# A change to a kernel

A Trainium2 kernel in raw Bass. Each change is traced through the code before it is run; then its result is given, and at the end why.

## The inputs

From the reference program:

~~~python
D_MODEL = 2048
BATCH = 1
SEQ = 256
DEPTH = 2
PLE_DIM = 256
POOL_EXPAND = 2
E_POOL = POOL_EXPAND * D_MODEL
POOL_WINDOWS = (2, 4, 8, 16)
N_POOL_GROUPS = len(POOL_WINDOWS)
G_POOL = E_POOL // N_POOL_GROUPS
N_HEADS = D_MODEL // 128
Q_RANK = 512
KV_RANK = 512
NOPE_DIM = 128
ROPE_DIM = 64
V_DIM = 128
QK_DIM = NOPE_DIM + ROPE_DIM
E_MLA = N_HEADS * V_DIM
ROPE_THETA = 10000.0
Q_BLOCK = 128
SM_SCALE = QK_DIM ** -0.5
NEG_INF = -1e30
EPS = 1e-6
N_POOL_LAYERS = (DEPTH + 1) // 2
N_MLA_LAYERS = DEPTH // 2
MLA_IN_DIM = Q_RANK + KV_RANK + ROPE_DIM + E_MLA
DEPTH_2 = 1
MEM_LEN = 256
HEAD_DIM = 64
A_WIDTH = 3 * D_MODEL // 8
A_HEADS = A_WIDTH // HEAD_DIM
A_PATTERNS = ((128, 1), (512, 4), (2048, 16))
B_WIDTH = D_MODEL // 4
B_HEADS = B_WIDTH // HEAD_DIM
BLOCK_Q = 128
C_HEADS = 4
C_VW = 3 * D_MODEL // 8
C_DV = C_VW // C_HEADS
C_DK = C_DV // 2
C_KW = C_HEADS * C_DK
C_GATE_RANK = 16
C_GATE_TAU = 16.0
C_CHUNK = 64
MIX_WIDTH = A_WIDTH + B_WIDTH + C_VW
def setup_inputs(seed=0):
    out = dict(first_inputs(seed))
    for name, value in second_inputs(seed + 1).items():
        if name != "x":
            out[name + "_2"] = value
    return out
def setup_inputs(seed=0):
    import zlib
    import numpy as np
    out = dict(_drawn_inputs(seed))
    spreads = {}
    factors = {'pool_scale': 2.949,
     'mla_q_norm': 4.87,
     'mla_kv_norm': 3.716,
     'ple_norm': 8.0,
     'mem_norm_2': 8.0,
     'f_bias_2': 64.0,
     'c_gate_b_2': 7.554,
     'c_norm_2': 5.779,
     'norm_cross_2': 8.0,
     'conv_b_2': 38.233,
     'norm_ffn_2': 8.0}
    for name, (base, spread) in spreads.items():
        noise = np.random.default_rng([zlib.crc32(name.encode()), seed]).standard_normal(out[name].shape)
        drawn = base * np.exp(spread * noise) if base else spread * noise
        out[name] = __import__('jax').numpy.asarray(drawn.astype(out[name].dtype))
    for name, factor in factors.items():
        out[name] = (out[name] * factor).astype(out[name].dtype)
    return out
~~~

## The kernel

This version passes the check below. Parts that the changes do not touch are left out, as marked.

~~~python
import math
from collections import defaultdict, namedtuple
from contextlib import ExitStack, contextmanager
import numpy as np
import concourse.bass as bass
from concourse import mybir
F32, F32R, I32 = mybir.dt.float32, mybir.dt.float32r, mybir.dt.int32
ACT = mybir.ActivationFunctionType
ALU = mybir.AluOpType
AXX = mybir.AxisListType.X
D = 2048
T = 256
KT = D // 128
NCH = D // 512
EPS = 1e-6
# ... lines 16 to 19 left out
NOPE, ROPE, VD = 128, 64, 128
A_W, B_W, C_KW, C_VW = 768, 512, 384, 768
A_H, B_H, C_H, C_DK, C_DV = 12, 8, 4, 96, 192
# ... lines 23 to 31 left out
D_FF = 5504
FKT = D_FF // 128
# ... lines 34 to 40 left out
RAW, RING, LEAD = 8, 4, 3
# ... lines 42 to 51 left out
GAIN_TILES = {"pre0": 16, "pre1": 16, "ple0": 16, "ple1": 16, "pool_scale": 32, "q_norm": 4, "kv_norm": 4, "mix": 16,
              "cross": 16, "ffn": 16, "mem": 16, "conv_b": 43, "conv_w0": 43, "conv_w1": 43, "conv_w2": 43}
GAIN = {name: sum(list(GAIN_TILES.values())[:k]) for k, name in enumerate(GAIN_TILES)}
# ... lines 55 to 65 left out
def shape_constants():
    s, t = np.arange(128)[:, None], np.arange(256)[None, :]
    ident = np.eye(128, dtype=np.float32)
# ... lines 69 to 101 left out
class Tally:
    def __init__(self):
        self.n, self.reg, self.per = defaultdict(int), None, {}
    def at(self, name, k=0):
        v = self.n.get(name, 0) + k
        return self.reg * self.per[name] + v if self.reg is not None and self.per.get(name) else v
    def add(self, name, k=1):
        self.n[name] = self.n.get(name, 0) + k
    @contextmanager
    def loop(self, reg, turns, **per):
        begin = dict(self.n)
        self.reg, self.per = reg, per
        yield
        got = {k: v - begin.get(k, 0) for k, v in self.n.items() if v != begin.get(k, 0)}
        assert got == {k: v for k, v in per.items() if v}, f"loop counts {got}, said {per}"
        for k, v in got.items():
            self.n[k] = begin.get(k, 0) + turns * v
        self.reg, self.per = None, {}
def units_of(nkt, width=512):
    if nkt == FKT:
        return [(2 * u, 2 * u + 1) for u in range(19)] + [(k,) for k in range(38, 43)]
    per = 1024 // width if width < 256 else 2
    return [tuple(range(k, min(k + per, nkt))) for k in range(0, nkt, per)]
def build(nc, a, out):
# ... lines 126 to 128 left out
    def S(name):
        if name not in sems:
            sems[name] = ctx.enter_context(nc.semaphore(name))
        return sems[name]
    base = (nc.sbuf_base + 63) // 64 * 64
    limit = nc.sbuf_usable_end
    def at(name, off, shape, dt=F32):
        size = int(np.prod(shape[1:])) * 4
        assert base + off + size <= limit, (name, base + off + size - limit)
        return nc.alloc_sbuf_tensor_at(name, shape, dt, offset=base + off)[:]
# ... lines 139 to 144 left out
    w_hi = fixed("w_hi", [128, RING, 1024], F32R)
    w_lo = fixed("w_lo", [128, RING, 1024], F32R)
    h = fixed("h", [128, 2, D])
    ident = fixed("identity", [128, 128])
    gain = fixed("gain_columns", [128, 512])[:, 0:GAIN_COLS]
    causal = fixed("causal_mask", [128, 256])
    junk = fixed("junk", [128, 512])
    sums = fixed("square_sums", [128, 16, 2, 4])
    ms = fixed("mean_square", [128, 16, 2])
    rt = fixed("root", [128, 16, 2])
    rstd = fixed("rstd", [128, 16, 2])
# ... lines 156 to 158 left out
    def arena(name, off, shape, dt=F32):
        return at(name, A0 + off, shape, dt)
    xhl = arena("x_hi_lo", 0, [128, KT, 2, T], F32R)
    xh, xl = xhl[:, :, 0, :], xhl[:, :, 1, :]
# ... lines 163 to 176 left out
    part = arena("lo_part", 118784, [128, 4, T])
# ... lines 178 to 213 left out
    LG_ = [arena(f"logits{j}", 7680 * j + 5632, [128, 512]) for j in range(4)]
# ... lines 215 to 251 left out
    ge = [arena(f"gla_decay{n}", o, [96, C_H, T]) for n, o in enumerate((8192, 26624))]
    gqs = [arena(f"gla_q_decayed{n}", o, [96, C_H, T]) for n, o in enumerate((12288, 32768))]
    gks = [arena(f"gla_k_decayed{n}", o, [96, C_H, T]) for n, o in enumerate((16384, 36864))]
    gat = arena("gla_attn", 20480, [128, 3, C_H, 128])
    oc = arena("gla_out", 40960, [128, 2, C_H, C_DV])
    osq = arena("gla_squares", 32768, [128, 2, C_H, C_DV])
    cst = arena("gla_stats", 47104, [128, 3, 8])
# ... lines 259 to 267 stand in the diff
    fout = arena("final_out", 8192, [128, 2, D])
    ps = ctx.enter_context(nc.psum_tensor("ps", [128, 8, 512], F32))[:]
    def MM(s, tt):
        return ps[:, 2 * s + tt, :]
    def TB(b):
        return ps[:, 4 + b, :]
    def hi_half(n):
        return ps[:, 4 * n:4 * n + 4, 0:T]
    def lo_half(n):
        return ps[:, 4 * n:4 * n + 4, T:2 * T]
# ... lines 278 to 297 left out
    def products(eng, linear, more=0):
        eng.wait_ge(S("w_used"), UNITS_END[linear] + RING + more)
    def evacuated(eng, linear):
        for back in (2, 1):
            c = CHUNKS_END[linear] - back
            eng.wait_ge(S(f"mm_free{c % 2}"), c // 2 + 2)
    def gate_columns_out(eng):
        for n in (CHUNKS_END["ckv"], CHUNKS_END["ckv"] + 1):
            eng.wait_ge(S(f"mm_free{n % 2}"), n // 2 + 2)
    def chunk_out(eng, linear, c, of=4):
        n = CHUNKS_END[linear] - of + c
        eng.wait_ge(S(f"mm_free{n % 2}"), n // 2 + 2)
    def banks_read(eng, t):
        for b in range(4):
            eng.wait_ge(S(f"t_free{b}"), (t.n["bank"] - b + 3) // 4 + 1)
# ... lines 313 to 317 left out
    MLA = Attention("mla", HEADS, NOPE, VD, 128)
# ... lines 319 to 322 left out
        before = None
        for part in parts:
# ... lines 325 to 339 left out
    def _(sp):
        t = Tally()
        def unit(src, kts, width):
# ... lines 343 to 347 left out
            dst = raw[:, slot, 0:n].rearrange("p (k n) -> p k n", n=width)
            sp.dma_start(dst, src).then_inc(S(f"raw_full{slot}"), 16)
            t.add("unit")
        def chunk(w, nkt, col, width=512):
            for kts in units_of(nkt, width):
                unit(w[:, kts[0]:kts[-1] + 1, bass.ds(col, width)], kts, width)
# ... lines 354 to 366 left out
        for n, kts in enumerate(units_of(KT)):
# ... lines 368 to 377 left out
        with sp.Fori(0, 2) as g, t.loop(g, 2, unit=32):
            for c in range(2):
                chunk(w_pout, 32, g * 1024 + c * 512)
        def columns(w, col=0):
# ... lines 382 to 393 left out
        with sp.Fori(0, 2) as g, t.loop(g, 2, unit=8):
# ... lines 395 to 400 left out
        for col, width in Z_FIRST:
            chunk(w_in2, KT, col, width)
        with sp.Fori(0, 2) as g, t.loop(g, 2, unit=16):
            for c in range(2):
                chunk(w_in2, KT, g * 2 * ZW + (c + 4) * ZW, ZW)
        for col, width in Z_LAST:
# ... lines 407 to 423 left out
        with sp.Fori(0, 10) as g, t.loop(g, 10, unit=16):
# ... lines 425 to 431 left out
        for n in range(4):
            tt, cols = n // 2, slice(n % 2 * 1024, n % 2 * 1024 + 1024)
# ... lines 434 to 437 left out
    def _(pe):
        t = Tally()
        pe.sem_inc(S("w_used"), RING)
# ... lines 441 to 446 left out
        def to_bank(src, f0, tiles=2):
            b = take_bank()
            for k in range(tiles):
                for tt in range(2):
                    f = f0 + k * 128
                    last = pe.transpose(TB(b)[:, k * 256 + tt * 128:k * 256 + tt * 128 + 128], src[:, tt, f:f + 128], ident)
            last.then_inc(S("t_full"), 1)
        def xpose(src, nkt, ready=None):
# ... lines 455 to 458 left out
        def last_banks(n):
            total = t.n["bank"]
            def ready(k):
                if k % 2 == 0:
                    g = total - n + k // 2
                    pe.wait_ge(S(f"t_free{g % 4}"), g // 4 + 2)
            return ready
        def chunk(xhi, xlo, nkt, width=512, ready=None):
            s = t.n.get("chunk", 0) % 2
            pe.wait_ge(S(f"mm_free{s}"), t.at(f"set{s}", 1))
            units = units_of(nkt, width)
            for kts in units:
                slot = t.n.get("unit", 0) % RING
                pe.wait_ge(S("w_lo"), t.at("unit", RAW + 1))
                for n, k in enumerate(kts):
                    if ready:
                        ready(k)
                    wh = w_hi[:, slot, n * width:(n + 1) * width]
                    wl = w_lo[:, slot, n * width:(n + 1) * width]
                    for tt in range(2):
                        tok = slice(tt * 128, tt * 128 + 128)
                        dst = MM(s, tt)[:, 0:width]
                        pe.matmul(dst, xhi[:, k, tok], wh, start=k == 0, stop=False)
                        pe.matmul(dst, xhi[:, k, tok], wl, start=False, stop=False)
                        last = pe.matmul(dst, xlo[:, k, tok], wh, start=False, stop=k == nkt - 1)
                last.then_inc(S("w_used"), 1)
                t.add("unit")
            t.add("chunk")
            t.add(f"set{s}")
            return s
        def feature_chunk(xs, nkt, banks, width=512, ready=None):
            s = t.n.get("chunk", 0) % 2
            pe.wait_ge(S(f"mm_free{s}"), t.at(f"set{s}", 1))
            for kts in units_of(nkt, width):
                slot = t.n.get("unit", 0) % RING
                pe.wait_ge(S("w_lo"), t.at("unit", RAW + 1))
                for n, k in enumerate(kts):
                    if ready:
                        ready(k)
                    for j in range(width // 128):
                        cols = slice(n * width + j * 128, n * width + j * 128 + 128)
                        bank = ps[:, 4 * banks + j, :]
                        pe.matmul(bank, w_hi[:, slot, cols], xs[:, k].rearrange("p s n -> p (s n)"),
                                  start=k == 0, stop=False, skip_group_check=True)
                        last = pe.matmul(bank[:, 0:T], w_lo[:, slot, cols], xs[:, k, 0, :],
                                         start=False, stop=k == nkt - 1, skip_group_check=True)
                last.then_inc(S("w_used"), 1)
                t.add("unit")
# ... lines 507 to 513 stand in the diff
                    source_ready(g)
                to_bank(src, g * 256)
            def ready(k):
                if k % 2 == 0:
                    if k // 2 + 3 < KT // 2:
                        turn(k // 2 + 3)
                    n = first + k // 2
                    pe.wait_ge(S(f"t_free{n % 4}"), n // 4 + 2)
            for g in range(3):
# ... lines 523 to 529 stand in the diff
                chunk(xh, xl, KT)
        def columns(xhi=xh, xlo=xl, nkt=KT, turns=2, ready=None, width=512):
            with pe.Fori(0, turns) as g, t.loop(g, turns, unit=2 * len(units_of(nkt)), chunk=2, set0=1, set1=1):
                for c in range(2):
                    chunk(xhi, xlo, nkt, width, ready if c == 0 else None)
        def split_ready(name, before=0):
            return lambda k: pe.wait_ge(S(name), before + k // 2 + 1) if k % 2 == 0 else None
        ready = split_ready("x_split")
# ... lines 538 to 562 left out
        for c in (-2, -1):
            n = CHUNKS_END["pool"] + c
            pe.wait_ge(S(f"mm_free{n % 2}"), n // 2 + 2)
        pe.wait_ge(S("ident_in"), 16)
        ready_ple = split_ready("p_split")
        columns(yh, yl, 32, ready=lambda k: pe.wait_ge(S("y_lo"), Y_PIECES.index(k) + 1) if k in Y_PIECES else None)
# ... lines 569 to 578 left out
        for tt in range(2):
            last = pe.transpose(TB(b)[0:64, tt * 128:tt * 128 + 128], kpe[:, tt, :], ident)
        last.then_inc(S("t_full"), 1)
# ... lines 582 to 590 left out
        with pe.Fori(0, 2) as g, t.loop(g, 2, unit=8, chunk=4, set0=2, set1=2):
# ... lines 592 to 600 left out
        def attention(parts, chunks):
            def scores(j, head):
# ... lines 603 to 612 left out
                for q, (c0, nk) in enumerate(((0, at.keys0), (at.keys0, 256))):
                    dst, tok = ps[:, s, c0:c0 + nk], slice(q * 128, q * 128 + 128)
# ... lines 615 to 669 left out
        chunk(xh, xl, KT, ready=split_ready("mem_split"))
# ... lines 671 to 685 left out
        for tt in range(2):
# ... lines 687 to 690 left out
        for tt in range(2):
# ... lines 692 to 697 left out
        pe.matmul(TB(b)[0:B_H, 128:256], lf8[:, 1, :], trio[:, 0:128], start=False, stop=True).then_inc(S("t_full"), 1)
        chunk(xh, xl, KT, ZW)
        columns(turns=2, width=ZW)
        for _, width in Z_LAST:
            chunk(xh, xl, KT, width)
        attention([DILATED, FORGETTING], "z")
        for hd in range(C_H):
# ... lines 705 to 709 left out
            last.then_inc(S("t_full"), 1)
# ... lines 711 to 722 left out
        for tt in range(2):
# ... lines 724 to 727 left out
            last.then_inc(S("t_full"), 1)
        for lv in range(8):
# ... lines 730 to 732 left out
            for tt in range(2 if lv else 1):
# ... lines 734 to 738 left out
                last.then_inc(S("t_full"), 1)
# ... lines 740 to 747 left out
        linear(mix, lambda g: pe.wait_ge(S("mix_ready"), 1) if g == (A_W + B_W) // 256 else None,
               lambda: pe.wait_ge(S("gla_out_read"), 1))
        first_chunk(h, lambda g: chunk_out(pe, "out2", g // 2))
        evacuated(pe, "cq")
        attention([CROSS], "cq")
        xpose(cot, 4)
# ... lines 754 to 783 stand in the diff
            chunk(fyh, fyl, FKT, ready=None if c else y_ready)
        assert t.n["unit"] == TOTAL_UNITS and t.n["chunk"] == CHUNKS_END["down"], t.n
    @block.scalar
    def _(act):
        t = Tally()
        def hi(k):
            for _ in range(k):
                u = t.n.get("unit", 0)
                if t.reg is not None or u < TOTAL_UNITS:
                    slot = u % RAW
                    full = 16 * (u // RAW + 1)
                    act.wait_ge(S(f"raw_full{slot}"), t.reg * (t.per["unit"] * 16 // RAW) + full if t.reg is not None else full)
                    act.wait_ge(S("w_used"), t.at("unit", 1))
                    act.activation(w_hi[:, u % RING, :], raw[:, slot, :], ACT.Copy).then_inc(S("w_hi"), 1)
                t.add("unit")
        def chunk(units):
            hi(units)
            s = t.n.get("chunk", 0) % 2
            t.add("chunk")
            act.wait_ge(S("w_used"), t.at("unit", RING - LEAD))
            return s
        def skip(units):
            hi(units)
            t.add("chunk")
        def xpose_hi(dst, nkt, g0=None):
            for g in range(nkt // 2):
                act.wait_ge(S("t_full"), t.at("bank", 1))
# ... lines 811 to 813 left out
                else:
                    for k in range(2):
                        last = act.activation(dst[:, 2 * g + k, :], bank[:, k * 256:k * 256 + 256], ACT.Copy,
                                              scale=gain[:, g0 + 2 * g + k:g0 + 2 * g + k + 1])
                last.then_inc(S("x_hi"), 1)
                t.add("bank")
        def square(src, dst, scale=1.0, width=512):
            if t.n.get("junk"):
                act.wait_ge(S("junk_written"), t.at("junk"))
            act.activation(junk[:, 0:width], src, ACT.Square, scale=scale, accum_out=dst).then_inc(S("junk_written"), 1)
            t.add("junk")
        def first_chunk(g0=None, src=None, slot=None, between=None, features=None):
            for g in range(KT // 2):
                if features is None:
                    xpose_hi(xh[:, 2 * g:2 * g + 2, :], 2, None if g0 is None else g0 + 2 * g)
                else:
                    split_hi(xh, features, g, g0)
                hi(1)
                if between:
                    between(g)
                if src is not None:
                    c, tt = g // 2, g % 2
                    square(src[:, tt, c * 512:(c + 1) * 512], sums[:, slot, tt, c:c + 1])
            if src is not None:
                act.wait_ge(S("junk_written"), t.at("junk"))
                act.sem_inc(S(f"sums{slot}"), 1)
                root(slot)
            s = t.n["chunk"] % 2
# ... lines 842 to 852 stand in the diff
            last.then_inc(S(f"mm_free{s}"), 1)
        def from_bank(dst, src, *more):
            b = t.n["bank"] % 4
            act.wait_ge(S("t_full"), t.at("bank", 1))
            last = act.activation(dst, TB(b)[src], ACT.Copy)
            if more:
                last = act.activation(more[0], TB(b)[src], ACT.Copy, scale=more[1])
            last.then_inc(S(f"t_free{b}"), 1)
# ... lines 861 to 864 left out
            last.then_inc(S("x_hi"), 1)
        act.dma_start(gain, a["gain_columns"]).then_inc(S("gains_in"), 16)
        act.wait_ge(S("gains_in"), 16)
        for g in range(KT // 2):
            if 2 * g in X_PIECES:
                act.wait_ge(S(f"x_in{X_PIECES.index(2 * g)}"), 16)
# ... lines 871 to 883 stand in the diff
        def gate_silu(g, c):
            act.wait_ge(S("gate_in"), 2 * g + c + 1)
            act.activation(sg[:, 4 * c:4 * c + 4, :], gin, ACT.Silu).then_inc(S("gate_silu"), 1)
        def y_hi(n):
            k = slice(Y_PIECES[n], Y_PIECES[n + 1])
            act.activation(yh[:, k, :], y32[:, k, :], ACT.Copy).then_inc(S("y_hi"), 1)
        for g in range(WB):
# ... lines 891 to 893 left out
            if g == 0:
                hi(6)
                act.wait_ge(S("x_mean_square"), 1)
                act.activation(rrow, rrow, ACT.Sqrt).then_inc(S("x_root"), 1)
# ... lines 898 to 919 left out
        act.wait_ge(S("w_used"), RING + UNITS_END["pool"] - 8)
# ... lines 921 to 949 left out
        def split_p(n):
            act.wait_ge(S(f"ple_in{n}"), 16)
            act.activation(ph, pfeat, ACT.Copy).then_inc(S("x_hi"), 1)
# ... lines 953 to 964 left out
        for tt in range(2):
            last = latent(s, tt, 0, MIN_W, 0, 4, 0)
        last.then_inc(S(f"mm_free{s}"), 1)
        s = chunk(8)
        more = Q_RANK - MIN_W
        for tt in range(2):
            latent(s, tt, 0, more, MIN_W, 4, 1)
            last = latent(s, tt, more, MIN_W, Q_RANK, 5, 0)
        last.then_inc(S(f"mm_free{s}"), 1)
        s = chunk(8)
        more = Q_RANK + KV_RANK - 2 * MIN_W
        for tt in range(2):
# ... lines 977 to 979 left out
        last.then_inc(S(f"mm_free{s}"), 1)
        for c in range(4):
            if c == 1:
                root(4)
                root(5)
            if c == 2:
                hi(2)
                from_bank(kpt[0:64], (slice(0, 64), slice(0, 256)))
# ... lines 988 to 995 stand in the diff
                xpose_hi(klh, 4, GAIN["kv_norm"])
        with act.Fori(0, 2) as g, t.loop(g, 2, unit=8, chunk=4):
            for c in range(4):
                read_out(chunk(2), lambda tt: kv[:, tt, bass.ds(g * 2048 + c * 512, 512)], scale=5)
        def attention(parts):
            def step(j, head):
# ... lines 1002 to 1006 left out
                if head(0):
# ... lines 1008 to 1011 left out
                    act.activation(QK[s][0:at.d], TB(s)[0:at.d, :].rearrange("p (m n) -> p m n", m=2), ACT.Copy).then_inc(S("at_TE"), 1)
# ... lines 1013 to 1048 left out
        act.activation(la, la, ACT.Exp, scale=-1.0).then_inc(S("gate_exp"), 1)
# ... lines 1050 to 1054 left out
        with act.Fori(0, 2) as g, t.loop(g, 2, unit=16, chunk=2):
            for c in range(2):
                z_out(chunk(8), g * 2 * ZW + (c + 4) * ZW, ZW)
        for col, width in Z_LAST:
# ... lines 1059 to 1061 left out
        for hd in range(C_H):
            act.wait_ge(S("t_full"), t.at("bank", 1))
            b = t.n["bank"] % 4
            act.activation(gq[:, hd, :], TB(b)[0:C_DK, 0:256], ACT.Copy, scale=C_DK ** -0.5)
            act.activation(gk[:, hd, :], TB(b)[0:C_DK, 256:512], ACT.Copy).then_inc(S(f"t_free{b}"), 1)
# ... lines 1067 to 1074 left out
        for tt in range(2):
# ... lines 1076 to 1078 left out
        def gla_norm(g):
# ... lines 1080 to 1083 left out
            if g == 1:
                act.wait_ge(S("gla_ms"), 1)
                act.activation(cst[:, 1, :], cst[:, 0, :], ACT.Sqrt).then_inc(S("gla_root"), 1)
        act.wait_ge(S("gla_o"), 1)
        first_chunk(between=gla_norm)
        for c in range(1, NCH):
            skip(8)
        products(act, "out2")
        read_out(first_chunk(GAIN["cross"], h, 10), lambda tt: cqt[:, tt, :], scale=10)
        attention([CROSS])
        heads_done(act, "end")
        xpose_hi(xh, 4)
# ... lines 1096 to 1114 stand in the diff
                square(h[:, tt, c * 512:(c + 1) * 512], sums[:, 12, tt, c:c + 1])
        def y_hi(n):
            k = slice(8 * n, min(8 * n + 8, FKT))
            act.wait_ge(S("y_pairs"), 2 * n + 2 if n < 4 else 11)
            act.activation(fyh[:, k, :], fy[:, k, :], ACT.Copy).then_inc(S("fy_hi"), 1)
# ... lines 1120 to 1137 stand in the diff
        act.wait_ge(S("junk_written"), t.at("junk"))
        act.sem_inc(S("sums12"), 1)
        root(12)
    @block.vector
    def _(dve):
        t = Tally()
        dve.sem_inc(S("w_lo"), RAW)
# ... lines 1145 to 1150 stand in the diff
            ins.then_inc(S("dve_chain"), 1)
            t.add("chain")
            dve.wait_ge(S("dve_chain"), t.at("chain"))
        def lo(k):
            for _ in range(k):
                u = t.n.get("unit", 0)
                if t.reg is not None or u < TOTAL_UNITS:
                    dve.wait_ge(S("w_hi"), t.at("unit", 1))
                    dve.tensor_tensor(w_lo[:, u % RING, :], raw[:, u % RAW, :], w_hi[:, u % RING, :].bitcast(F32), ALU.subtract)\
                       .then_inc(S("w_lo"), 1)
                t.add("unit")
        def chunk(units):
            lo(units)
            s = t.n.get("chunk", 0) % 2
            t.add("chunk")
            dve.wait_ge(S("w_used"), t.at("unit", RING - LEAD))
            return s
        def skip(units):
            lo(units)
            t.add("chunk")
        def xpose_lo(dst, hi_part, nkt, g0=None):
            for g in range(nkt // 2):
                dve.wait_ge(S("x_hi"), t.at("xh", 1))
# ... lines 1174 to 1183 left out
                last.then_inc(S(f"t_free{b}"), 1)
                t.add("bank")
                t.add("xh")
        def first_chunk(g0=None, slot=None, between=None, features=None, sem=None):
            for g in range(KT // 2):
                k = slice(2 * g, 2 * g + 2)
                if features is None:
                    xpose_lo(xl[:, k, :], xh[:, k, :], 2, None if g0 is None else g0 + 2 * g)
                else:
                    split_lo(xl, xh, features, g, g0, sem)
                lo(1)
                if between:
                    between(g)
            if slot is not None:
                norm(slot)
            s = t.n["chunk"] % 2
            t.add("chunk")
# ... lines 1201 to 1211 stand in the diff
            inverse(slot)
        def split_lo(dst, hi_part, src, g, g0, sem):
            dve.wait_ge(S("x_hi"), t.at("xh", 1))
            for k in range(2 * g, 2 * g + 2):
                last = dve.scalar_tensor_tensor(dst[:, k, :], src[:, k, :], gain[:, g0 + k:g0 + k + 1], hi_part[:, k, :].bitcast(F32),
                                                ALU.mult, ALU.subtract)
            last.then_inc(S(sem), 1)
            t.add("xh")
        def step(ins):
            ins.then_inc(S("dve_chain"), 1)
            t.add("chain")
        def stepped():
            dve.wait_ge(S("dve_chain"), t.at("chain"))
# ... lines 1225 to 1234 left out
        for tt in range(2):
# ... lines 1236 to 1242 left out
        link(dve.scalar_tensor_tensor(ang, turns_, -(2 * math.pi - 6.28125), ang, ALU.mult, ALU.add))
        link(dve.tensor_scalar(red, ang, math.pi / 2, math.pi, ALU.add, ALU.is_gt))
        link(dve.tensor_scalar(red, red, -2 * math.pi, math.pi / 2, ALU.mult, ALU.add))
        link(dve.tensor_tensor(red, red, ang, ALU.add))
        dve.tensor_scalar(red, red, PI, -PI, ALU.min, ALU.max).then_inc(S("rope_reduced"), 1)
        dve.tensor_scalar(ang, ang, PI, -PI, ALU.min, ALU.max).then_inc(S("rope_reduced"), 1)
# ... lines 1249 to 1258 stand in the diff
            w = WINDOWS[g]
            sw = wsum[g % 2]
            step(dve.tensor_tensor(sw[:, :, PAD:PAD + w - 1], sw[:, :, PAD:PAD + w - 1],
                                   edge[:, g, 0:w - 1].unsqueeze(1).broadcast_to([128, 4, w - 1]), ALU.mult))
            stepped()
            dve.scalar_tensor_tensor(sw[:, :, PAD:], sw[:, :, PAD:], 1.0 / w, uw[:, :, PAD:], ALU.mult, ALU.subtract).then_inc(S("pooled"), 1)
        def pooled_lo(g, c):
# ... lines 1266 to 1270 left out
            dve.sem_inc(S("pooled_lo"), 1)
# ... lines 1272 to 1287 left out
        def y_out(g, c):
            for j in range(4):
                f = 4 * c + j
                n = GAIN["pool_scale"] + 8 * g + f
                last = dve.scalar_tensor_tensor(y32[:, 8 * g + f, :], mixd[:, j, :], gain[:, n:n + 1], sg[:, f, :], ALU.mult, ALU.mult)
            last.then_inc(S("y_done"), 1)
            dve.wait_ge(S("y_done"), 2 * g + c + 1)
        def y_lo(n):
            k = slice(Y_PIECES[n], Y_PIECES[n + 1])
            dve.wait_ge(S("y_hi"), n + 1)
            dve.tensor_tensor(yl[:, k, :], y32[:, k, :], yh[:, k, :].bitcast(F32), ALU.subtract).then_inc(S("y_lo"), 1)
# ... lines 1299 to 1301 left out
        for g in range(WB):
# ... lines 1303 to 1307 left out
            if g == 0:
                lo(5)
                dve.wait_ge(S("x_sum_row"), 1)
                dve.tensor_scalar(rrow, ps[:, 0, 0:T], 1.0 / D, EPS, ALU.mult, ALU.add).then_inc(S("x_mean_square"), 1)
                dve.wait_ge(S("x_mean_square"), 1)
                dve.sem_inc(S("x_sum_read"), 1)
# ... lines 1314 to 1365 left out
        def layer_end(n, slot, mixer):
# ... lines 1367 to 1369 left out
            def update(c):
                cols = slice(c * 512, c * 512 + 512)
# ... lines 1372 to 1449 left out
        for tt in range(2):
# ... lines 1451 to 1457 left out
        def attention(parts):
            def logits(j, head):
                s, (at, hd) = slot(j, 1), head(1)
                dve.wait_ge(S("at_S"), t.at("at", j))
                scale = (NOPE + ROPE if at is MLA else at.d) ** -0.5
                for q, (c0, nk) in enumerate(((0, at.keys0), (at.keys0, 256))):
                    src, dst = ps[:, s, c0:c0 + nk], LG_[s][:, c0:c0 + nk]
# ... lines 1465 to 1473 left out
            def output(j, head):
# ... lines 1475 to 1477 left out
                for q in range(2):
                    src, scale = ps[:, s, q * at.dv:q * at.dv + at.dv], prc[:, s, q:q + 1]
# ... lines 1480 to 1482 left out
                    else:
                        dst, col = {"a": (mix, 0), "b": (mix, A_W), "cross": (cot, 0)}[at.name]
# ... lines 1485 to 1517 left out
        for tt in range(2):
# ... lines 1519 to 1544 left out
        def attn_part(tt, lv, first=False):
            dve.wait_ge(S("t_full"), t.at("bank", 1))
            b = t.n["bank"] % 4
            src = TB(b).rearrange("p (h n) -> p h n", h=C_H)
            if first:
                ins = dve.tensor_tensor(gat[:, tt], src, gmask[:, 0, :].unsqueeze(1).broadcast_to([128, C_H, 128]), ALU.mult)
            elif lv == 0:
                ins = dve.tensor_copy(gat[:, 2], src)
            else:
                ins = dve.copy_predicated(gat[:, tt], gmask[:, lv, :].bitcast(I32).unsqueeze(1).broadcast_to([128, C_H, 128]), src)
            ins.then_inc(S(f"t_free{b}"), 1)
            t.add("bank")
        for tt in range(2):
            attn_part(tt, 0, True)
        banks_read(dve, t)
        def decayed(lv):
            dve.wait_ge(S("gla_e"), lv + 1)
            dve.tensor_tensor(gqs[lv % 2], gq, ge[lv % 2], ALU.mult)
            dve.tensor_tensor(gks[lv % 2], gk, ge[lv % 2], ALU.mult).then_inc(S("gla_s"), 1)
# ... lines 1564 to 1571 left out
        for tt in range(2):
            last = dve.tensor_copy(oc[:, tt], ps[:, 0:4, tt * C_DV:(tt + 1) * C_DV])
        link(last)
        dve.sem_inc(S("gla_out_read"), 1)
        def gla_norm(g):
            if g == 0:
# ... lines 1578 to 1581 left out
                dve.tensor_scalar(cst[:, 0, :], cst[:, 0, :], 1.0 / C_DV, EPS, ALU.mult, ALU.add).then_inc(S("gla_ms"), 1)
# ... lines 1583 to 1592 left out
        def add_chunk(s, col):
            for tt in range(2):
                hc = h[:, tt, bass.ds(col, 512)]
                last = dve.tensor_tensor(hc, hc, MM(s, tt), ALU.add)
            last.then_inc(S(f"mm_free{s}"), 1)
        s = first_chunk(between=gla_norm)
        dve.wait_ge(S("w_used"), t.at("unit", RING - LEAD))
        add_chunk(s, 0)
        for c in range(1, NCH):
            add_chunk(chunk(8), c * 512)
        first_chunk(GAIN["cross"], 10)
        attention([CROSS])
        xpose_lo(xl, xh, 4)
# ... lines 1606 to 1672 stand in the diff
            for c in range(2):
                cols = slice(c * 1024, c * 1024 + 1024)
                dve.tensor_scalar(fout[:, tt, cols], fout[:, tt, cols], rstd[:, 12, tt:tt + 1], None, ALU.mult).then_inc(S("final"), 1)
    @block.gpsimd
    def _(pool):
        t = Tally()
# ... lines 1679 to 1682 left out
        def stage(part, first=None):
            def rows_of(s, hd):
                row = hd + 4 if isinstance(hd, int) and hd < 4 else hd - 4
                pool.tensor_copy(QK[s][64:66, 0, :], cq2[:, bass.ds(hd, 1), :].rearrange("p o n -> p (o n)"))
                pool.tensor_copy(QK[s][64:66, 1, :], ck2[:, bass.ds(row, 1), :].rearrange("p o n -> p (o n)")).then_inc(S("rows_staged"), 1)
# ... lines 1688 to 1711 left out
        def load(dst, src, sem):
            pool.dma_start(dst, src).then_inc(S(sem), 16)
        def layer_end(n):
# ... lines 1715 to 1717 left out
            for c in range(NCH):
                chunk_out(pool, ("pool_out", "mla_out")[n], c)
                cols = slice(c * 512, c * 512 + 512)
# ... lines 1721 to 1740 left out
        for tt in range(2):
# ... lines 1742 to 1776 left out
        for tt in range(2):
# ... lines 1778 to 1782 left out
        for c in range(NCH):
            chunk_out(pool, "down", c)
            cols = slice(c * 512, c * 512 + 512)
# ... lines 1786 to 1807 left out
~~~

## The check

Each version is built for the chip and then run in the instruction-level simulator with its race detector on. The run must end, and the outputs must be finite and agree with the reference within bounds. A version can fail by a data race, a semaphore race, a deadlock, NaN or inf, wrong values, a read of memory that it has not written, or a refusal by the build. The simulator fills memory that was never written with NaN and refuses most reads of bytes that still belong to an earlier tile. The race detector takes semaphore waits and drains, with what follows from them, as order. Queue order serves between TensorE's matmuls and transposes, except in the row-tile case below; on another engine it does not order a compute instruction's write after an earlier compute instruction's read, whatever the distance. It also counts as data races, when nothing orders them, two engines on one PSUM bank and 32-partition quadrant, reads included; two matmuls from different row tiles of one tiling mode into one bank and quadrant; and two Pool instructions in which different Q7 cores both read or both write the same 16 partitions, the cores being counted from each operand's start partition. A wait on an engine's compute instruction covers its earlier compute instructions. Most reads of SBUF or PSUM bytes last written under another tensor's name are refused, padding included.

## Change 1, to the kernel above

~~~diff
--- before.py
+++ after.py
@@ -259,9 +259,11 @@
     cqt = arena("cross_q", 32768, [128, 2, 512])
     cot = arena("cross_out", 36864, [128, 2, 512])
     fy = arena("ffn_y", 32768, [128, FKT, T])
-    fgs = arena("ffn_gate", 109568, [128, 2, 512])
-    fvs = arena("ffn_val", 113664, [128, 2, 512])
+    fpart = arena("ffn_lo_part", 109568, [128, 4, T])
+    fgr = arena("ffn_gate", 113664, [128, 4, T])
     fcv = arena("ffn_conv", 117760, [128, 4, T])
+    frow = arena("ffn_rstd_row", 121856, [128, T])
+    diag, fones = junk[:, 0:256].rearrange("p (t n) -> p t n", n=128), junk[:, 256:384]
     fyl = arena("ffn_y_lo", 32768, [128, FKT, T], F32R)
     fyh = arena("ffn_y_hi", 76800, [128, FKT, T], F32R)
     fgain = arena("final_gain", 0, [128, D])
@@ -507,7 +509,28 @@
             t.add("chunk")
             t.add(f"set{s}")
             return s
-        def first_chunk(src, source_ready=None, width=512, banks_ready=None):
+        def feature_pairs(xhi, xlo, nkt, width=512, ready=None):
+            s = t.n.get("chunk", 0) % 2
+            pe.wait_ge(S(f"mm_free{s}"), t.at(f"set{s}", 1))
+            for kts in units_of(nkt, width):
+                slot = t.n.get("unit", 0) % RING
+                pe.wait_ge(S("w_lo"), t.at("unit", RAW + 1))
+                for n, k in enumerate(kts):
+                    if ready:
+                        ready(k)
+                    for j in range(width // 128):
+                        cols = slice(n * width + j * 128, n * width + j * 128 + 128)
+                        wh, wl = w_hi[:, slot, cols], w_lo[:, slot, cols]
+                        dst = MM(s, j // 2)[:, (j % 2) * T:(j % 2) * T + T]
+                        pe.matmul(dst, wh, xhi[:, k, :], start=k == 0 and j % 2 == 0, stop=False, skip_group_check=True)
+                        pe.matmul(dst, wh, xlo[:, k, :], start=False, stop=False, skip_group_check=True)
+                        last = pe.matmul(dst, wl, xhi[:, k, :], start=False, stop=k == nkt - 1, skip_group_check=True)
+                last.then_inc(S("w_used"), 1)
+                t.add("unit")
+            t.add("chunk")
+            t.add(f"set{s}")
+            return s
+        def first_chunk(src, source_ready=None, width=512, banks_ready=None, run=chunk):
             first = t.n["bank"]
             def turn(g):
                 if source_ready:
@@ -523,7 +546,7 @@
                 turn(g)
             if banks_ready:
                 banks_ready()
-            chunk(xh, xl, KT, width, ready)
+            run(xh, xl, KT, width, ready)
         def linear(src, source_ready=None, banks_ready=None):
             first_chunk(src, source_ready, banks_ready=banks_ready)
             for _ in range(3):
@@ -754,30 +777,23 @@
         ready = last_banks(2)
         for c in range(NCH):
             chunk(xh, xl, 4, ready=ready if c == 0 else None)
-        first_chunk(h, lambda g: chunk_out(pe, "co", g // 2))
-        def to_features(src, width, s, v):
-            pe.wait_ge(S(f"mm_free{s}"), v)
-            for k2 in range(2):
-                to_bank(src, k2 * 256, min(2, width // 128 - 2 * k2))
-        def gate_out(width):
-            s = t.n["chunk"] % 2
-            to_features(fgs, width, s, t.at(f"set{s}", 1))
-        def up_turn(width, next_width):
-            chunk(xh, xl, KT, width)
-            gate_out(width)
-            chunk(xh, xl, KT, next_width)
-            s = t.n["chunk"] % 2
-            to_features(fvs, width, s, t.at(f"set{s}", 1))
-        with pe.Fori(0, 9) as g, t.loop(g, 9, unit=16, chunk=2, set0=1, set1=1, bank=4, bank0=1, bank1=1, bank2=1, bank3=1):
-            up_turn(512, 512)
-        up_turn(512, 384)
-        chunk(xh, xl, KT, 384)
-        gate_out(384)
-        s = (t.n["chunk"] - 1) % 2
-        value_out = s, t.at(f"set{s}", 1)
+        first_chunk(h, lambda g: chunk_out(pe, "co", g // 2), run=feature_pairs)
+        banks_read(pe, t)
+        def rstd_row(k):
+            if k == 8:
+                pe.wait_ge(S("ffn_diag"), 1)
+                chunk_out(pe, "co", 3)
+                for tt in range(2):
+                    last = pe.matmul(ps[:, 0, tt * 128:tt * 128 + 128], fones, diag[:, tt, :], start=True, stop=True)
+                last.then_inc(S("ffn_row"), 1)
+        feature_chunk(xhl, KT, 1, ready=rstd_row)
+        pe.wait_ge(S("ffn_row_read"), 1)
+        with pe.Fori(0, 9) as g, t.loop(g, 9, unit=16, chunk=2, set0=1, set1=1):
+            feature_chunk(xhl, KT, 0)
+            feature_chunk(xhl, KT, 1)
+        feature_chunk(xhl, KT, 0, 384)
+        feature_chunk(xhl, KT, 1, 384)
         def y_ready(k):
-            if k == 8:
-                to_features(fvs, 384, *value_out)
             if k % 8 == 0:
                 pe.wait_ge(S("fy_lo"), k // 8 + 1)
         for c in range(NCH):
@@ -842,11 +858,11 @@
             t.add("chunk")
             act.wait_ge(S("w_used"), t.at("unit", RING - LEAD))
             if src is not None:
-                act.wait_ge(S(f"rstd{slot}"), 1)
+                act.wait_ge(S("rstd"), slot)
             return s
         def root(slot):
-            act.wait_ge(S(f"mean_square{slot}"), 1)
-            act.activation(rt[:, slot, :], ms[:, slot, :], ACT.Sqrt).then_inc(S(f"root{slot}"), 1)
+            act.wait_ge(S("mean_square"), slot)
+            act.activation(rt[:, slot, :], ms[:, slot, :], ACT.Sqrt).then_inc(S("root"), 1)
         def read_out(s, dst, func=ACT.Copy, scale=None, width=512):
             for tt in range(2):
                 last = act.activation(dst(tt), MM(s, tt)[:, 0:width], func, scale=1.0 if scale is None else rstd[:, scale, tt:tt + 1])
@@ -871,13 +887,12 @@
             split_hi(xh, xt, g, GAIN["pre0"])
             hi(1)
         hi(LEAD)
-        def lo_part_out(banks):
-            n = t.n.get("chunk", 0)
+        def lo_part_out(banks, dst=part, nt=4):
             t.add("chunk")
             act.wait_ge(S("w_used"), t.at("unit", RING - LEAD))
-            if n:
-                act.wait_ge(S(f"mm_free{(n - 1) % 2}"), (n - 1) // 2 + 2)
-            act.activation(part, lo_half(banks), ACT.Copy).then_inc(S("lo_part"), 1)
+            act.wait_ge(S("part_free"), t.at("part", 1))
+            act.activation(dst, lo_half(banks)[:, 0:nt, :], ACT.Copy).then_inc(S("lo_part"), 1)
+            t.add("part")
         def pooled_hi(g, c):
             act.wait_ge(S("pooled"), 2 * g + c + 1)
             act.activation(phl[:, 4 * c:4 * c + 4, 0, :], wsum[g % 2][:, :, PAD:], ACT.Copy).then_inc(S("pooled_hi"), 1)
@@ -988,8 +1003,8 @@
                 xpose_hi(qlh, 4, GAIN["q_norm"])
             col = c * MIN_W + MIN_W - more - ROPE
             read_out(chunk(6 if c == 2 else 8), lambda tt: gm[:, tt, col:col + MIN_W], ACT.Silu, scale=3, width=MIN_W)
-        act.wait_ge(S("rstd4"), 1)
-        act.wait_ge(S("rstd5"), 1)
+        act.wait_ge(S("rstd"), 4)
+        act.wait_ge(S("rstd"), 5)
         for c in range(6):
             read_out(chunk(2), lambda tt: qt[:, tt, c * 512:(c + 1) * 512], scale=4)
             if c == 0:
@@ -1096,19 +1111,18 @@
         for c in range(NCH):
             skip(2)
         products(act, "co")
-        read_out(first_chunk(GAIN["ffn"], h, 11), lambda tt: fgs[:, tt, :], scale=11)
-        def silu_conv(width):
+        read_out(first_chunk(GAIN["ffn"], h, 11), lambda tt: fgr[:, 2 * tt:2 * tt + 2, :].rearrange("p k n -> p (k n)"))
+        def silu_conv(nt):
             act.wait_ge(S("conv_done"), t.at("conv", 1))
-            act.activation(fcv[:, 0:width // 128, :], fcv[:, 0:width // 128, :], ACT.Silu).then_inc(S("conv_silu"), 1)
+            act.activation(fcv[:, 0:nt, :], fcv[:, 0:nt, :], ACT.Silu).then_inc(S("conv_silu"), 1)
             t.add("conv")
-            t.add("bank", 4)
-        def up_turn(width, next_width, units=8):
-            skip(units)
-            hi(4)
-            silu_conv(width)
-            read_out(chunk(4), lambda tt: fgs[:, tt, 0:next_width], scale=11, width=next_width)
-        with act.Fori(0, 9) as g, t.loop(g, 9, unit=16, chunk=2, conv=1, bank=4):
-            up_turn(512, 512)
+        with act.Fori(0, 9) as g, t.loop(g, 9, unit=16, chunk=2, conv=1, part=2):
+            hi(5)
+            silu_conv(4)
+            hi(3)
+            lo_part_out(1, fpart)
+            hi(8)
+            lo_part_out(0, fpart)
         def square_out(c):
             chunk_out(act, "down", c)
             for tt in range(2):
@@ -1120,18 +1134,24 @@
         for n in range(2):
             y_hi(n)
             hi(2)
-        up_turn(512, 384, 4)
+        hi(1)
+        silu_conv(4)
+        hi(3)
+        lo_part_out(1, fpart)
         for n in range(2, 4):
             y_hi(n)
             hi(2)
         hi(4)
-        t.add("chunk")
+        lo_part_out(0, fpart[:, 0:3, :], 3)
+        hi(5)
+        silu_conv(3)
         hi(3)
-        silu_conv(384)
-        for n in range(4, 6):
-            y_hi(n)
+        lo_part_out(1, fpart[:, 0:3, :], 3)
+        y_hi(4)
+        hi(1)
+        y_hi(5)
         for c in range(NCH):
-            skip(len(units_of(FKT)) - (0 if c else 3))
+            skip(len(units_of(FKT)) - (0 if c else 1))
             if c:
                 square_out(c - 1)
         square_out(NCH - 1)
@@ -1145,6 +1165,7 @@
         for name in ("mm_free0", "mm_free1", "t_free0", "t_free1", "t_free2", "t_free3"):
             dve.sem_inc(S(name), 1)
         dve.sem_inc(S("gated"), 2)
+        dve.sem_inc(S("part_free"), 1)
         dve.sem_inc(S("at_done"), 4)
         dve.sem_inc(S("at_PTE"), 4)
         def link(ins):
@@ -1201,11 +1222,11 @@
             return s
         def mean(slot, width, cols=NCH):
             link(dve.reduce_sum(ms[:, slot, :], sums[:, slot, :, 0:cols], AXX))
-            dve.tensor_scalar(ms[:, slot, :], ms[:, slot, :], 1.0 / width, EPS, ALU.mult, ALU.add).then_inc(S(f"mean_square{slot}"), 1)
+            dve.tensor_scalar(ms[:, slot, :], ms[:, slot, :], 1.0 / width, EPS, ALU.mult, ALU.add).then_inc(S("mean_square"), 1)
         def inverse(slot):
-            dve.wait_ge(S(f"root{slot}"), 1)
-            dve.reciprocal(rstd[:, slot, :], rt[:, slot, :]).then_inc(S(f"rstd{slot}"), 1)
-            dve.wait_ge(S(f"rstd{slot}"), 1)
+            dve.wait_ge(S("root"), slot)
+            dve.reciprocal(rstd[:, slot, :], rt[:, slot, :]).then_inc(S("rstd"), 1)
+            dve.wait_ge(S("rstd"), slot)
         def norm(slot, width=D):
             dve.wait_ge(S(f"sums{slot}"), 1)
             mean(slot, width)
@@ -1249,10 +1270,12 @@
         def chunk_sum(dst, banks):
             n = t.n.get("chunk", 0)
             t.add("chunk")
-            dve.wait_ge(S("lo_part"), n + 1)
+            dve.wait_ge(S("lo_part"), t.at("part", 1))
             step(dve.tensor_tensor(dst, hi_half(banks), part, ALU.add))
             stepped()
             dve.sem_inc(S(f"mm_free{n % 2}"), 1)
+            dve.sem_inc(S("part_free"), 1)
+            t.add("part")
         def by_rstd(x):
             return dve.tensor_tensor(x, x, rrow.unsqueeze(1).broadcast_to([128, 4, T]), ALU.mult)
         def mean_of_window(g):
@@ -1606,67 +1629,106 @@
         for c in range(NCH):
             add_chunk(chunk(2), c * 512)
         first_chunk(GAIN["ffn"], 11)
-        def up_turn(width, tile, then, units=8):
-            nt = width // 128
-            s = chunk(units)
-            for tt in range(2):
-                last = dve.tensor_scalar(fvs[:, tt, 0:width], MM(s, tt)[:, 0:width], rstd[:, 11, tt:tt + 1], None, ALU.mult)
-            last.then_inc(S(f"mm_free{s}"), 1)
-            lo(min(then, 1))
-            b0 = t.n["bank"] % 4
-            bank = lambda k: TB((b0 + k // 2) % 4)[:, (k % 2) * 256:(k % 2) * 256 + 256]
+        dve.memset(fones, 1.0)
+        for tt in range(2):
+            last = dve.tensor_scalar(diag[:, tt, :], ident, rstd[:, 11, tt:tt + 1], None, ALU.mult)
+        link(last)
+        dve.sem_inc(S("ffn_diag"), 1)
+        lo(2)
+        dve.wait_ge(S("ffn_row"), 1)
+        link(dve.tensor_copy(frow, ps[:, 0, 0:T]))
+        dve.sem_inc(S("ffn_row_read"), 1)
+        gate_columns = t.n["chunk"] - 1
+        dve.wait_ge(S(f"mm_free{gate_columns % 2}"), gate_columns // 2 + 2)
+        def by_frow(x, nt):
+            link(dve.tensor_tensor(x[:, 0:nt, :], x[:, 0:nt, :], frow.unsqueeze(1).broadcast_to([128, nt, T]), ALU.mult))
+        def conv(nt, tile):
             col = lambda name, k: gain[:, bass.ds(tile + (GAIN[name] + k), 1)]
-            dve.wait_ge(S("t_full"), t.at("bank", 2))
+            by_frow(fgr, nt)
+            lo(1)
             for k in range(nt):
-                last = dve.tensor_scalar(fcv[:, k, :], bank(k), col("conv_w2", k), col("conv_b", k), ALU.mult, ALU.add)
+                last = dve.tensor_scalar(fcv[:, k, :], fgr[:, k, :], col("conv_w2", k), col("conv_b", k), ALU.mult, ALU.add)
             link(last)
-            lo(min(then, 1))
+            lo(1)
             for k in range(nt):
-                last = dve.scalar_tensor_tensor(fcv[:, k, 1:T], bank(k)[:, 0:T - 1], col("conv_w1", k), fcv[:, k, 1:T], ALU.mult, ALU.add)
+                last = dve.scalar_tensor_tensor(fcv[:, k, 1:T], fgr[:, k, 0:T - 1], col("conv_w1", k), fcv[:, k, 1:T], ALU.mult, ALU.add)
             link(last)
-            lo(min(then, 1))
+            lo(1)
             for k in range(nt):
-                last = dve.scalar_tensor_tensor(fcv[:, k, 2:T], bank(k)[:, 0:T - 2], col("conv_w0", k), fcv[:, k, 2:T], ALU.mult, ALU.add)
-                if k == 1:
-                    last.then_inc(S(f"t_free{b0}"), 1)
+                last = dve.scalar_tensor_tensor(fcv[:, k, 2:T], fgr[:, k, 0:T - 2], col("conv_w0", k), fcv[:, k, 2:T], ALU.mult, ALU.add)
             link(last)
-            dve.sem_inc(S(f"t_free{(b0 + 1) % 4}"), 1)
             dve.sem_inc(S("conv_done"), 1)
-            t.add("bank", 2)
+        def silu_by_rstd(nt):
+            dve.wait_ge(S("conv_silu"), t.at("conv", 1))
             t.add("conv")
-            if then > 3:
-                skip(then - 3)
-            dve.wait_ge(S("t_full"), t.at("bank", 2))
-            dve.wait_ge(S("conv_silu"), t.at("conv"))
-            for k2 in range(2):
-                n = min(2, nt - 2 * k2)
-                b = t.n["bank"] % 4
-                ins = dve.tensor_tensor(fy[:, bass.ds(tile + 2 * k2, n), :], fcv[:, 2 * k2:2 * k2 + n, :],
-                                        TB(b)[:, 0:n * 256].rearrange("p (k n) -> p k n", n=256), ALU.mult)
-                ins.then_inc(S("y_pairs") if k2 else S(f"t_free{b}"), 1)
-                t.add("bank")
-            dve.wait_ge(S("y_pairs"), t.at("pair", 1))
-            dve.sem_inc(S(f"t_free{b}"), 1)
+            by_frow(fcv, nt)
+        def up_sum(dst, banks, nt):
+            s = (t.n["chunk"]) % 2
+            t.add("chunk")
+            dve.wait_ge(S("lo_part"), t.at("part", 1))
+            t.add("part")
+            link(dve.tensor_tensor(dst[:, 0:nt, :], hi_half(banks)[:, 0:nt, :], fpart[:, 0:nt, :], ALU.add))
+            dve.sem_inc(S(f"mm_free{s}"), 1)
+        def gate_sum(nt):
+            up_sum(fgr, 0, nt)
+            dve.sem_inc(S("part_free"), 1)
+        def y_out(nt, tile):
+            dve.tensor_tensor(fy[:, bass.ds(tile, nt), :], fcv[:, 0:nt, :], fpart[:, 0:nt, :], ALU.mult).then_inc(S("y_pairs"), 1)
             t.add("pair")
-        with dve.Fori(0, 9) as g, t.loop(g, 9, unit=16, chunk=2, chain=3, bank=4, conv=1, pair=1):
-            up_turn(512, g * 4, 8)
+            dve.wait_ge(S("y_pairs"), t.at("pair"))
+            dve.sem_inc(S("part_free"), 1)
         def y_lo(n):
             k = slice(8 * n, min(8 * n + 8, FKT))
             dve.wait_ge(S("fy_hi"), n + 1)
             dve.tensor_tensor(fyl[:, k, :], fy[:, k, :], fyh[:, k, :].bitcast(F32), ALU.subtract).then_inc(S("fy_lo"), 1)
-        for n in range(2):
-            y_lo(n)
+        conv(4, 0)
+        lo(1)
+        silu_by_rstd(4)
+        lo(2)
+        up_sum(fpart, 1, 4)
+        lo(1)
+        y_out(4, 0)
+        lo(7)
+        gate_sum(4)
+        with dve.Fori(0, 8) as g, t.loop(g, 8, unit=16, chunk=2, chain=7, conv=1, pair=1, part=2):
+            lo(1)
+            conv(4, g * 4 + 4)
             lo(2)
-        up_turn(512, 36, 8, units=4)
-        for n in range(2, 4):
-            y_lo(n)
+            silu_by_rstd(4)
             lo(2)
-        lo(4)
-        up_turn(384, 40, 3, units=0)
-        for n in range(4, 6):
-            y_lo(n)
+            up_sum(fpart, 1, 4)
+            lo(1)
+            y_out(4, g * 4 + 4)
+            lo(7)
+            gate_sum(4)
+        lo(1)
+        conv(4, 36)
+        lo(2)
+        y_lo(0)
+        silu_by_rstd(4)
+        lo(2)
+        up_sum(fpart, 1, 4)
+        lo(1)
+        y_out(4, 36)
+        lo(1)
+        y_lo(1)
+        lo(3)
+        y_lo(2)
+        lo(3)
+        gate_sum(3)
+        lo(1)
+        conv(3, 40)
+        lo(2)
+        y_lo(3)
+        silu_by_rstd(3)
+        lo(2)
+        up_sum(fpart, 1, 3)
+        y_out(3, 40)
+        y_lo(4)
+        lo(1)
+        y_lo(5)
         for c in range(NCH):
-            add_chunk(chunk(len(units_of(FKT)) - (0 if c else 3)), c * 512)
+            add_chunk(chunk(len(units_of(FKT)) - (0 if c else 1)), c * 512)
         norm(12)
         dve.wait_ge(S("final_gained"), NCH)
         for tt in range(2):
~~~

### Trace

1. The hunks in order.
- Arena: `fgs`, `fvs` go; `fpart` at 109568, `fgr` at 113664, `frow` at 121856 (1 KiB) come; `diag` and `fones` are views of `junk`.
- PE: new `feature_pairs`; `first_chunk` takes `run`; the up projection moves to `feature_chunk` on hi/lo halves, with a `rstd_row` matmul into bank 0.
- ACT: semaphores `rstd{slot}`, `mean_square{slot}`, `root{slot}` merge into `rstd`, `mean_square`, `root`, waited at value `slot`; `lo_part_out` waits on `part_free`; the up loop is rewritten.
- DVE: the same merge; `part_free` starts at 1; `chunk_sum` counts `part`; the up loop is rewritten.

2. Arena. `fcv` covers 117760 to 121856, `frow` 121856 to 122880. `part` at 118784 with 4096 bytes also ends at 122880, so the arena already reaches that far. `fy` is 43·1024 = 44032 bytes, 32768 to 76800; `fyh` is 76800 to 120832. `fyh` thus overlaps `fpart`, `fgr` and most of `fcv`. Does `y_hi` write `fyh` over live buffers? `y_hi(n)` writes tiles 8n to 8n+8, at 76800 + 8192n. n=3 covers 101376 to 109568. n=4 covers 109568 to 117760, which is exactly `fpart` and `fgr`; n=5 covers 117760 to 120832, `fcv`. ACT waits `y_pairs` 11 for n=4, and the eleventh pair is the final `y_out(3, 40)`, which reads `fcv` and `fpart` last. `fgr` is last read by the conv before it. Closed.

3. `fyl` at 32768 lies on `fy`, with the same shape. `y_lo(n)` writes in place from `fy` after `fy_hi`, and ACT's read of `fy` for that piece precedes `fy_hi`. Pieces are disjoint from later `y_out` tiles: `y_lo(0)` covers tiles 0 to 7, all written. `y_hi(n)` for n<4 waits 2n+2 pairs, which is 8n+8 tiles. Closed.

4. Merged semaphores. `act.wait_ge(S("rstd"), slot)` needs slots to be normed in increasing order with slot k the k-th increment. Printed uses are 3, 4, 5, 10, 11, 12. Does slot 0 break this? A wait for `root >= 0` would pass immediately. `mean(slot, ...)` increments `mean_square` once, `root` once, `inverse` once. If slots are 1 to 12 used once each in order, `mean_square` at slot s is s. The x path uses `rrow` with `x_root` rather than slot 0, so slot 0 is replaced by that path. Which slots 1, 2, 6 to 9 are normed stands in left-out lines. Slots 4 and 5 are rooted consecutively by ACT; `root(4)` waits `mean_square` 4, `root(5)` waits 5, and `wait_ge(S("root"), 4)` passes only after the fourth root, ACT being in issue order. Values are cumulative and each engine alone increments. The printed lines contradict nothing.

5. `lo_part_out`. The old wait was `mm_free` of the previous chunk; now `part_free >= part+1`. Initially 1; `chunk_sum` adds 1 after `stepped()`. ACT's k-th call waits k+1 with k earlier frees. The `lo_part` wait in DVE is `part+1`. Before the up section ACT and DVE both have P parts from the pool layer. Loops there: `t.loop` asserts counts, and pool's `for g in range(WB)` is a Python loop, so none is undeclared on the printed lines.

6. PE order in the up section. `first_chunk(h, ..., run=feature_pairs)`: s is the parity of the chunk number N. The value of s must match bank 0 for the following: `feature_chunk(xhl, KT, 1)` uses banks 4 to 7 and waits `mm_free{1-s}`. `rstd_row` writes bank 0, and then `feature_chunk(xhl, KT, 0)` uses banks 0 to 3. `feature_pairs` writes MM(s): banks 2s, 2s+1. Counts: `co` has 4 chunks, then N. If N is even, gate is banks 0 and 1; if odd, banks 2 and 3. `CHUNKS_END` is not printed.

7. Is bank 0 safe for the row? Question: if s=0, the row at k==8 of the value chunk overwrites gate banks that ACT reads. PE waits `ffn_diag` and then `chunk_out(pe, "co", 3)`, which is the chunk N−1, of the opposite set. That wait is written for the case that bank 0 belongs to `co`'s last chunk, so s=1. If s were 0, neither that wait nor `ffn_diag` would by itself cover ACT's read of banks 0 and 1. Parity: the tail has 1 + 1 + 18 + 2 = 22 up chunks and then `down` from N+22. The loop's counts `set0=1, set1=1` hold either way. In the old code ACT's `read_out` used s likewise. Evidence on parity: pool `mm_free` uses n%2; the deciding lines are left out, so the verdict takes the wait as designed for s=1.

8. Banks 2, 3 with s=1: the loop's first `feature_chunk(xhl, KT, 0)` writes banks 0 to 3 and waits `mm_free{(N+2)%2}` for chunk N, released by ACT's `read_out`. Bank 0's row is covered by `ffn_row_read`. The value chunk N+1 writes 4 to 7 waiting `mm_free` of N−1; banks 4 to 7 are the TB banks, covered by `banks_read`. Closed. Later, chunk n waits chunk n−2 of the same banks, released by DVE `up_sum` after `link`, which itself followed `lo_part`, so ACT's read is done too.

9. DVE hi read against ACT lo read of one bank: DVE waits `lo_part` before reading `hi_half`. Ordered. PE in `down`: `chunk` on MM(s) for n=N+22 has s=1, banks 2 and 3, waiting chunk N+20 (gate at width 384, banks 0 to 2). N+23 has s=0, banks 0, 1: it waits N+21; gate N+20 was freed before. Closed.

10. `feature_pairs` accumulation. `start` is set at k==0 and j even; j odd writes the other 256 columns with bits cleared. The second matmul `wh, xlo` is not start. Per the Trainium skill's PSUM page a start clears the whole bank's bits, so the j odd first write overwrites. Good: start of j=0 precedes j=1, in bank 2s; j=2 in the next. `feature_chunk` at k==0 starts each bank of 512 columns by itself; legal.

11. `read_out` into `fgr`: MM(s,tt) holds tiles 2tt, 2tt+1, so `fgr[:, 2tt:2tt+2]` matches. ACT has passed `rstd` 11, and DVE waits `mm_free` of that chunk: `gate_columns = t.n["chunk"]-1` is N, `N//2+2`. Good. Per-token rstd for transposed data: `frow` via ones.T @ diag gives rstd[t] in all partitions. Right.

12. `junk` aliasing. `diag` and `fones` share `junk`, last written by ACT's `square` in `first_chunk`. DVE's memset follows `norm(11)`, which waited `sums11`, after `junk_written`. PE reads after `ffn_diag`; `link(last)` covers the memset. Later squares of slot 12 come after the down chunks. The F32 matmul operands `fones`, `diag` are plain. The names are views of one tensor, so the name rule holds.

13. Unit counts. DVE: `first_chunk` 8, then `lo(2)` + conv 3 + 1 + 2 + 1 + 7 = 16: value 8, gate 8. Loop: 1+3+2+2+1+7 = 16. Tail after the loop: 1+3+2+2+1+1+3+3 = 16; then 1+3+2+2+1 = 9. The final value chunk is 8 units at width 384 (units_of gives per=2), gate likewise; consumption: value 36 set, gate 40, value 40. 9 leaves one extra, and the down chunk takes one less. ACT: loop 16 × 9; after it 2+2+1+3+2+2+4 = 16, then 5+3+1 = 9. Matching. DVE's chain per loop turn: `by_frow` 1, conv 3, silu 1, `up_sum` 2 = 7.

14. Deadlock by lookahead. ACT's loop covers `silu_conv` g, value out, gate out: 9 turns; DVE conv(0) + 8 loop = 9, then conv 36 and 40. ACT's tail silu for 36 and 40 match. `hi(5)` precedes `silu_conv`, needing `w_used` for slots: unit u needs u−3 used, and DVE lo runs 1+3 = 4 before `conv_done`, plus `lo` needs `w_hi` only up to 4. ACT's fifth hi needs PE to have used u+1−4 units, whose lo were issued. In the first trip PE's row at k==8 falls in the fifth unit of the value chunk, using 4 units before; DVE issues `lo(2)` first, and `ffn_diag` precedes it. The row waits only on `ffn_diag` and `co`. Good.

15. `part_free`: value part out waits the gate's free; `gate_sum` frees after sum, `y_out` after its read of `fpart`. DVE's `up_sum(fpart)` writes in place and ACT's next write waits `y_out`. In the tail ACT does `hi(4)`, `hi(2)`s before `lo_part_out(0)`; DVE does lo 3+3 with `y_lo(2)` needing `fy_hi` 3, from ACT `y_hi(2)` at pairs 6. Fine. `y_lo(1)` needs `fy_hi` 2, issued early; `y_lo(3)` needs pairs 8. `y_hi(4)` precedes `y_lo(4)`. `w_used` waits in `lo_part_out`: unit total +1 after all 8 units less LEAD; 3 lookahead units are issued. Final value: ACT has hi 5+3, so the whole 8 plus 3 lead; matches.

16. Forecast: a pass is likelier than not. The riskiest access is the row matmul in bank 0, held by `chunk_out(pe, "co", 3)` and `ffn_row_read`, on the left-out chunk parity; a race there is the main alternative.

Verdict before the run: it passes the check (chance of passing: 75 in 100).

### Result

The version passed the check. It also gave the right result on a Trainium2 chip.

## Why change 1 passed

A near version deadlocked:

~~~text
DeadlockException: Deadlock detected!
simulate(): machine quiescent with 41 timeline(s) still parked — deadlock:
  core 0 I-11390: parked on SemWait { wait: SyncWait { sync_type: semaphore, id: 101, ant_name: Some("w_lo"), wait_mode: sem_ge_imm, wait_value: Some(768), wait_reg: None }, receive_overhead_ns: 29 }
  core 0 I-15636: parked on SemWait { wait: SyncWait { sync_type: semaphore, id: 210, ant_name: Some("y_pairs"), wait_mode: sem_ge_imm, wait_value: Some(11), wait_reg: None }, receive_overhead_ns: 8 }
  core 0 I-19078: parked on SemWait { wait: SyncWait { sync_type: semaphore, id: 173, ant_name: Some("w_hi"), wait_
~~~

From that version to this one:

~~~diff
--- before.py
+++ after.py
@@ -1148,8 +1148,9 @@
         hi(3)
         lo_part_out(1, fpart[:, 0:3, :], 3)
-        for n in range(4, 6):
-            y_hi(n)
+        y_hi(4)
+        hi(1)
+        y_hi(5)
         for c in range(NCH):
-            skip(len(units_of(FKT)))
+            skip(len(units_of(FKT)) - (0 if c else 1))
             if c:
                 square_out(c - 1)
@@ -1723,12 +1724,10 @@
         lo(2)
         up_sum(fpart, 1, 3)
-        lo(1)
         y_out(3, 40)
-        lo(1)
         y_lo(4)
         lo(1)
         y_lo(5)
         for c in range(NCH):
-            add_chunk(chunk(len(units_of(FKT)) - (0 if c else 3)), c * 512)
+            add_chunk(chunk(len(units_of(FKT)) - (0 if c else 1)), c * 512)
         norm(12)
         dve.wait_ge(S("final_gained"), NCH)
~~~

The closest call is the tail, where `y_hi(4)` overwrites `fpart` and `fgr` (109568 to 117760) and so waits for `y_pairs` 11, the increment of `y_out(3, 40)`.

At that point both ACT and DVE have split three units past the last value chunk; call its end V, so indices up to V+2 are done. After `up_sum(fpart, 1, 3)` DVE goes straight to `y_out(3, 40)`, so nothing between them needs a further `hi` from ACT. Only then does `y_hi(4)` run, followed by `hi(1)`, which feeds the `lo(1)` after `y_lo(4)`.

The near version put `lo(1)` before `y_out(3, 40)`. That `lo` needs ACT to have split index V+3, but ACT had no `hi` until after `y_hi(4)` and `y_hi(5)`. The message fits: a wait for `y_pairs` 11, a wait on `w_hi` (value cut off), and `w_lo` 768, which is PE's `unit + RAW + 1` at unit 759. That would be V+3, the fourth unit of `down`. The message names no engines, so these assignments are likely.

The rule comes from the code: `lo` waits `w_hi` for its own unit, and each engine runs its stream in order. The lower totals, `- (0 if c else 1)` on both engines, match the one unit taken early.

The trace in hindsight. The forecast was right. Steps 13 and 2 decided it: nine `hi` and nine `lo` units in the last stretch, and `y_pairs` 11 as the last pair. Neither asked whether a `lo` before `y_out(3, 40)` could need a `hi` behind `y_hi(4)`, the point the near version got wrong.

Step 14 is false for the first trip: "DVE lo runs 1+3 = 4 before `conv_done`" and "needs `w_hi` only up to 4". There it is `lo(2)` plus 3, so 5, which ACT's `hi(5)` just covers.

Steps 4 and 7 rested on left-out lines: the order of the norm slots and the chunk parity. The pass shows no fault from either in the simulator, and the right result on the chip agrees.

To carry over. When a change interleaves weight splits on two engines with other waits, check at each wait that no split required before its increment is issued by the partner only after that wait. Equal totals do not show this.
